# A change to a kernel

A Trainium2 kernel in raw Bass. Each change is traced through the code before it is run; then its result is given, and at the end why.

## The inputs

From the reference program:

~~~python
D_MODEL = 1024
BATCH = 1
SEQ = 512
DEPTH = 2
CHUNK = 64
RET_HEADS = 4
RET_HEAD_DIM = 128
RET_WIDTH = RET_HEADS * RET_HEAD_DIM
RWKV_HEADS = 8
RWKV_HEAD_DIM = 64
RWKV_WIDTH = RWKV_HEADS * RWKV_HEAD_DIM
DECAY_LORA = 64
AAA_LORA = 64
MV_LORA = 32
GATE_LORA = 160
D_FF = 2816
CONV_WIDTH = 3
ROPE_BASE = 10000.0
LN_EPS = 1e-5
RET_NORM_EPS = 1e-6
LNX_EPS = 64e-5
DEEPNORM_ALPHA = (2 * DEPTH) ** 0.25
DEEPNORM_BETA = (8 * DEPTH) ** -0.25
RWKV_SHIFT_WIDTH = 3 * RWKV_WIDTH + DECAY_LORA + AAA_LORA + GATE_LORA
IN_WIDTH = 4 * RET_WIDTH + RWKV_SHIFT_WIDTH + 2 * D_MODEL
kernel_name = 'hybrid_retention_rwkv7_deepnorm'
~~~

The reference program's inputs, by name, type and shape:

~~~text
x: float32 [1, 512, 1024]
w_in: float32 [2, 1024, 5920]
mu_shift: float32 [2, 1824]
w_vres_in: float32 [1, 1024, 32]
mu_vres: float32 [1, 32]
v0: float32 [1, 512]
v2: float32 [1, 32, 512]
w0: float32 [2, 512]
w2: float32 [2, 64, 512]
a0: float32 [2, 512]
a2: float32 [2, 64, 512]
g2: float32 [2, 160, 512]
k_k: float32 [2, 512]
k_a: float32 [2, 512]
r_k: float32 [2, 8, 64]
lnx_g: float32 [2, 512]
lnx_b: float32 [2, 512]
w_ret_o: float32 [2, 512, 1024]
w_rwkv_o: float32 [2, 512, 1024]
w_out: float32 [2, 1024, 1024]
ln1_g: float32 [2, 1024]
ln1_b: float32 [2, 1024]
w_up: float32 [2, 1024, 5632]
conv_w: float32 [2, 3, 2816]
conv_b: float32 [2, 2816]
w_down: float32 [2, 2816, 1024]
ln2_g: float32 [2, 1024]
ln2_b: float32 [2, 1024]
~~~

## The kernel

This version passes the check below. Parts that the changes do not touch are left out, as marked.

~~~python
from contextlib import ExitStack
import concourse.bass as bass
from concourse import mybir
F32 = mybir.dt.float32
F32R = mybir.dt.float32r
ACT = mybir.ActivationFunctionType
ALU = mybir.AluOpType
P = 128
LAYERS = 2
D = 1024
T = 512
KT = D // P
CH = 64
NCH = T // CH
RH = 4
RW_TILES = 4
FF = 2816
FT = FF // P
RING = 3
ALPHA = (2 * LAYERS) ** 0.25
LN_EPS, RET_EPS, LNX_EPS = 1e-5, 1e-6, 64e-5
LOG_DECAY = 0.6065306597126334
U_RET, U_RETV, U_LORA, U_RKV, U_GA, U_GB, U_OUT, U_UP, U_DOWN = 0, 12, 16, 19, 31, 43, 55, 63, 107
UNITS = 129
ALL_UNITS = LAYERS * UNITS
C_MU, C_W0, C_A0, C_V0, C_KK, C_KA, C_RK, C_LXG, C_LXB = 0, 15, 19, 23, 27, 31, 35, 39, 43
C_L1G, C_L1B, C_L2G, C_L2B, C_CW, C_CB, C_SEL = 47, 55, 63, 71, 79, 145, 167
C_LW, C_LG, C_LG2, C_LV = 168, 680, 1192, 1704
NPAR = 2216
K_ID, K_ONE, K_BLK, K_MASK, K_LEV, K_SCAN, K_EPS = 0, 128, 256, 384, 512, 896, 1408
NCONST = 1416
class Count:
    def __init__(self, sem, per_layer, credit=0):
        self.sem, self.per_layer, self.credit = sem, per_layer, credit
        self.base, self.k = credit, 0
    def layer(self, l):
        self.base, self.k = l * self.per_layer + self.credit, 0
    def inc(self, instruction):
        instruction.then_inc(self.sem, 1)
        self.k += 1
    def enter(self, i, each):
        self.saved, self.each = (self.base, self.k), each
        self.base = self.base + self.k + i * each
        self.k = 0
    def leave(self, turns):
        assert self.k == self.each, (self.sem, self.k, self.each)
        self.base, self.k = self.saved[0], self.saved[1] + self.each * turns
    def end(self):
        assert self.k == self.per_layer, (self.sem, self.k, self.per_layer)
    @property
    def now(self):
        return self.base + self.k
def build(nc, x_d, w_d, par_d, const_d, tab_d, out_d):
    with ExitStack() as ctx:
        base = 16512
        def at(name, shape, dt, offset):
            return nc.alloc_sbuf_tensor_at(name, shape, dt, offset=base + offset)
        KB = 1024
        raw = [at(f"raw{s}", [P, 8 * P], F32, s * 4 * KB) for s in range(RING)]
        hi = [at(f"hi{s}", [P, 8 * P], F32R, (12 + s * 4) * KB) for s in range(RING)]
        lo = [at(f"lo{s}", [P, 8 * P], F32R, (24 + s * 4) * KB) for s in range(RING)]
        xh = at("xh", [P, KT, T], F32R, 36 * KB)
        xl = at("xl", [P, KT, T], F32R, 52 * KB)
        o = 68 * KB
        cst = at("cst", [P, NCONST], F32, o)
        o += NCONST * 4
        par = at("par", [P, NPAR], F32, o)
# ... lines 68 to 71 left out
        R = o
        x_sum = at("x_sum", [P, KT, T], F32, R)
# ... lines 74 to 89 left out
        pi = at("pi", [P, 4, T], F32, q + 16 * KB + 8320)
        bon = at("bon", [P, 4, T], F32, q + 24 * KB + 8320)
        q += 32 * KB + 8320
        pc = at("pc", [P, NCH, 4], F32, q)
        nka = at("nka", [P, 4], F32, q + 128)
        q += 160
        tmp = [at(f"tmp{i}", [P, T], F32, q + i * 2 * KB) for i in range(4)]
        q += 8 * KB
        v_first = at("v_first", [P, 4, T], F32, q)
        q += 8 * KB
        assert base + q <= 229344, q
        c0 = R + 16 * KB
        arc = [at(f"arc{b}", [P, 4, 2, CH], F32, c0 + b * 2 * KB) for b in range(2)]
# ... lines 103 to 107 left out
        bkn = [at(f"bkn{b}", [P, T], F32, c1 + (4 + 2 * b) * KB) for b in range(2)]
        xt = [at(f"xt{b}", [CH, T], F32, c1 + (8 + 2 * b) * KB) for b in range(2)]
        xx = at("xx", [CH, T], F32, c1 + 12 * KB)
        z1 = at("z1", [CH, T], F32, c1 + 14 * KB)
        uv = tmp[0]
        ltm, rhs = tmp[1], tmp[2]
        hbd = at("hbd", [P, 4, P], F32, R + 32 * KB + 31840 + 32 * KB + 8320 + 160 + 6 * KB)
        hc = at("hc", [P, 4, CH], F32, R + 32 * KB + 25664)
        ht = at("ht", [P, 4, CH], F32, R + 32 * KB + 25664 + KB)
        yh = at("yh", [P, 4, T], F32R, R + 16 * KB)
        yl = at("yl", [P, 4, T], F32R, R + 24 * KB)
        b0 = R + 32 * KB + 31840
        mh = at("mh", [P, KT, T], F32R, b0)
        ml = at("ml", [P, KT, T], F32R, b0 + 16 * KB)
        ah = at("ah", [P, FT, T], F32R, R + 16 * KB)
        al = at("al", [P, FT, T], F32R, R + 60 * KB)
# ... lines 124 to 128 left out
        ps = ctx.enter_context(nc.psum_tensor("ps", [P, 8, 512], F32))
        def sem(name):
            return ctx.enter_context(nc.semaphore(name))
        raw_loaded = [sem(f"raw_loaded{s}") for s in range(RING)]
        hi_ready, lo_ready, unit_done = sem("hi_ready"), sem("lo_ready"), sem("unit_done")
        const_loaded, x_loaded, par_loaded = sem("const_loaded"), sem("x_loaded"), sem("par_loaded")
        tab_loaded = [sem(f"tab_loaded{i}") for i in range(2)]
        x_hi, x_split = sem("x_hi"), sem("x_split")
# ... lines 137 to 140 left out
        dve = sem("dve_step")
# ... lines 142 to 158 left out
        g_done, g_evac = sem("g_done"), sem("g_evac")
        y_mean, y_cent, y_sq, y_var, y_root, y_aff0, y_aff, y_out, y_hi, y_split = (
            sem(n) for n in ("y_mean", "y_cent", "y_sq", "y_var", "y_root", "y_aff0", "y_aff", "y_out", "y_hi",
                             "y_split"))
        mix_act, mix_sum, mix_hi, mix_split = (
            sem(n) for n in ("mix_act", "mix_sum", "mix_hi", "mix_split"))
        ln_acc, ln_mean, ln_cent, ln_sq, ln_var, ln_root, ln_norm, ln_aff = (
            sem(n) for n in ("ln_acc", "ln_mean", "ln_cent", "ln_sq", "ln_var", "ln_root", "ln_norm", "ln_aff"))
        ff_gate, ff_conv, ff_sig, ff_prod, ff_hi, ff_split = (
            sem(n) for n in ("ff_gate", "ff_conv", "ff_sig", "ff_prod", "ff_hi", "ff_split"))
        out_stored, cleared, chunk_clear = sem("out_stored"), sem("cleared"), sem("chunk_clear")
        gate_pe, gate_ac, gate_dve = sem("pe_gate"), sem("act_gate"), sem("dve_gate")
        ident = cst[:, K_ID:K_ID + P]
        ident64 = cst[0:CH, K_ID:K_ID + CH]
        ones = cst[:, K_ONE:K_ONE + P]
        blk = cst[:, K_BLK:K_BLK + P]
        def over(ap, n):
            return ap.unsqueeze(1).to_broadcast([ap.shape[0], n, ap.shape[1]])
        HALF = (slice(0, T // 2), slice(T // 2, T))
        Z_BANK, T_BANK = (4, 0), (3, 1)
        block = ctx.enter_context(nc.Block())
        @block.sync
        def _(sp):
            sp.dma_start(cst[:, :], const_d).then_inc(const_loaded, 16)
            for s in range(RING):
                sp.dma_start(raw[s][:, :], w_d[0, s]).then_inc(raw_loaded[s], 16)
                if s == 0:
                    sp.dma_start(x_sum[:, :, :], x_d.rearrange("(k p) t -> p k t", p=P)).then_inc(x_loaded, 16)
            with sp.Fori(1, ALL_UNITS // RING) as i:
                group = w_d[bass.ds(i, 1)].rearrange("a s p n -> (a s) p n")
                freed = [sp.snap(3 * i - 2 + s) for s in range(RING)]
                for s in range(RING):
                    sp.wait_ge(lo_ready, freed[s])
                    sp.dma_start(raw[s][:, :], group[s]).then_inc(raw_loaded[s], 16)
            for s in range(2):
                sp.wait_ge(lo_ready, ALL_UNITS - 2 + s)
                sp.dma_start(raw[s][:, :], w_d[ALL_UNITS // RING, s]).then_inc(raw_loaded[s], 16)
            sp.wait_ge(lo_ready, ALL_UNITS + 2)
        @block.gpsimd
        def _(pool):
            def low(s, n, first=False):
                pool.wait_ge(hi_ready, n + 1)
                if not first:
                    pool.wait_ge(unit_done, n - 1)
                nc.gpsimd.tensor_tensor(lo[s][:, :], raw[s][:, :], hi[s][:, :], ALU.subtract).then_inc(lo_ready, 1)
            for s in range(RING):
                low(s, s, True)
            with pool.Fori(1, ALL_UNITS // RING) as i:
                for s in range(RING):
                    low(s, 3 * i + s)
            low(0, ALL_UNITS)
            low(1, ALL_UNITS + 1)
        @block.scalar
        def _(a):
            A = nc.scalar.activation
            def split_x(j, src):
                A(xh[:, j, :], src, ACT.Copy).then_inc(x_hi, 1)
            def split(s, n, turn):
                a.wait_ge(raw_loaded[s], 16 * turn + 16)
                if not isinstance(n, int):
                    a.wait_ge(unit_done, n - 1)
                A(hi[s][:, :], raw[s][:, :], ACT.Copy).then_inc(hi_ready, 1)
            split(0, 0, 0)
            split(1, 1, 0)
            a.wait_ge(x_loaded, 16)
            for j in range(KT):
                split_x(j, x_sum[:, j, :])
            for s, n in ((z_evac, 3), (gate_act, 2), (mix_act, 2), (ff_gate, 2)):
                a.sem_inc(s, n)
            with a.Fori(0, LAYERS) as l:
                u0 = l * UNITS
                t0 = l * (UNITS // RING)
                def unit(k, i=None, each=0):
                    m = k + 2
                    n, turn = u0 + m, t0 + m // RING
                    if i is not None:
                        n, turn = n + i * each, turn + i * (each // RING)
                    split(m % RING, n, turn)
                    a.wait_ge(unit_done, n)
                def gated_wait(s, v):
                    a.wait_ge(s, v)
                    a.sem_inc(gate_ac, 1)
                a.wait_ge(x_split, 16 * l + 8)
                a.dma_start(par[:, :], par_d[bass.ds(l, 1)].rearrange("a p n -> (a p) n")).then_inc(par_loaded, 16)
                for i in range(2):
                    a.dma_start(tab[i][:, :], tab_d[i]).then_inc(tab_loaded[i], 16)
                with a.Fori(0, RH) as h:
                    for part in range(2):
# ... lines 247 to 249 left out
                        A(tmp[part][0:64, :], ps[64:128, part, :], ACT.Copy, scale=scale)
                        A(tmp[part][64:128, :], ps[0:64, part, :], ACT.Copy, scale=scale).then_inc(ret_evac, 1)
                    unit(U_RET + 2, h, 3)
                    a.wait_ge(ret_in, 12 * l + 3 * h + 3)
# ... lines 254 to 262 left out
                for k in range(3):
                    unit(U_LORA + k)
                    A(zl[:, k, 1:T + 1], ps[:, (U_LORA + k) % RING, :], ACT.Copy).then_inc(z_evac, 1)
                with a.Fori(0, RW_TILES) as p:
                    for k, z in enumerate((zr, zk, zv)):
# ... lines 268 to 270 left out
                        a.sem_inc(gate_ac, 1)
                        A(dst, ps[:, (U_RKV + k) % RING, :], ACT.Copy).then_inc(z_evac, 1)
                a.wait_ge(z_shifted, 15 * l + 3)
                A(zl[0:64, 0, 1:T + 1], zl[0:64, 0, 1:T + 1], ACT.Tanh).then_inc(lora_act, 1)
# ... lines 275 to 320 left out
                def stage(c, b):
                    a.sem_inc(gate_ac, 1)
                    for dst, z, off in (
                            (vc[:, :, CH:2 * CH], zv, CH), (bkc[:, :, 0, :], ka_, 0), (bkc[:, :, 1, :], zk, 1),
                            (arc[b][:, :, 0, :], kn, 0), (arc[b][:, :, 1, :], zr, 1)):
                        if isinstance(c, int):
                            src = z[:, :, off + c * CH:off + (c + 1) * CH]
                        else:
                            src = z[:, :, bass.ds(c * CH + off, CH)]
                        A(dst, src, ACT.Copy).then_inc(chunk_in, 1)
                def by_token(k, b):
                    for i, dst in enumerate((vz[b], bkn[b])):
                        a.wait_ge(tr_done, 2 * (8 * l + k) + i + 1)
                        A(dst[:, :], ps[:, (5, 2)[i], :], ACT.Copy).then_inc(tr_evac, 1)
                def z1_copy(k, level):
                    for half in range(2):
                        a.wait_ge(z1_done, 12 * (8 * l + k) + 2 * level + half + 1)
                        A(z1[:, HALF[half]], ps[0:CH, Z_BANK[half], HALF[half]], ACT.Copy).then_inc(z1_ready, 1)
                def rhs_copy(k):
                    a.wait_ge(rhs_done, 8 * l + k + 1)
                    A(rhs[0:CH, :], ps[CH:P, 4, :], ACT.Copy).then_inc(rhs_ready, 1)
                def y_copy(c, k):
                    gated_wait(y_done, 8 * l + k + 1)
                    if isinstance(c, int):
                        dst = zr[:, :, 1 + c * CH:1 + (c + 1) * CH]
                    else:
                        dst = zr[:, :, bass.ds(c * CH + 1, CH)]
                    A(dst, ps[:, 6, 0:4 * CH].rearrange("q (p t) -> q p t", p=4), ACT.Copy).then_inc(y_evac, 1)
# ... lines 349 to 352 left out
                for level in range(1, 6):
                    z1_copy(0, level)
                def chunk(c, b, k, last=False):
                    if not last:
                        a.wait_ge(tr_done, 2 * (8 * l + k) + 2)
# ... lines 358 to 379 left out
                for p in range(4):
                    a.wait_ge(y_var, 4 * l + p + 1)
                    A(tmp[p][:, :], ps[:, 4 + p, :], ACT.Sqrt, scale=1.0 / CH,
                      bias=cst[:, K_EPS + 2:K_EPS + 3]).then_inc(y_root, 1)
                for p in range(4):
                    a.wait_ge(y_aff0, 4 * l + p + 1)
                    A(zr[:, p, 1:T + 1], zr[:, p, 1:T + 1], ACT.Identity, scale=par[:, C_LXG + p:C_LXG + p + 1],
                      bias=par[:, C_LXB + p:C_LXB + p + 1]).then_inc(y_aff, 1)
                for p in range(4):
                    a.wait_ge(y_out, 4 * l + p + 1)
# ... lines 390 to 394 left out
                        A(tmp[k][:, :], ps[:, 1 + k, :], ACT.Sigmoid).then_inc(mix_act, 1)
                    unit(U_GB + 2, m, 3)
                    for k in range(2):
                        gated_wait(mix_sum, 8 * l + 2 * m + k + 3)
                        A(mh[:, bass.ds(2 * m + k, 1), :].rearrange("q a t -> q (a t)"), tmp[k][:, :], ACT.Copy)\
                            .then_inc(mix_hi, 1)
                def norm(n, gamma, beta):
                    for j in range(KT):
                        a.wait_ge(ln_cent, 8 * n + j + 1)
                        if j >= 4:
                            a.wait_ge(ln_var, 8 * n + j - 3)
                        A(tmp[j % 4][:, :], x_sum[:, j, :], ACT.Square).then_inc(ln_sq, 1)
                    a.wait_ge(ln_var, 8 * n + 8)
                    A(tmp[0][:, :], ps[:, 5, :], ACT.Sqrt, scale=1.0 / D, bias=cst[:, K_EPS:K_EPS + 1])\
                        .then_inc(ln_root, 1)
                    for j in range(KT):
                        a.wait_ge(ln_norm, 8 * n + j + 1)
                        A(x_sum[:, j, :], x_sum[:, j, :], ACT.Identity, scale=par[:, gamma + j:gamma + j + 1],
                          bias=par[:, beta + j:beta + j + 1]).then_inc(ln_aff, 1)
                        a.wait_ge(ln_aff, 8 * n + j + 1)
                        split_x(j, x_sum[:, j, :])
                for j in range(KT):
                    unit(U_OUT + j)
                norm(2 * l, C_L1G, C_L1B)
                def ff_pair(b, u, j, i=None):
                    n = 22 * l + j
                    unit(u, i, 6)
                    a.wait_ge(ff_split, n + 1)
                    A(cg[b][:, 2:T + 2], ps[:, u % RING, :], ACT.Copy)
                    a.sem_inc(gate_ac, 1)
                    if isinstance(j, int):
                        w2, cb = par[:, C_CW + 3 * j + 2:C_CW + 3 * j + 3], par[:, C_CB + j:C_CB + j + 1]
                    else:
                        w2, cb = par[:, bass.ds(C_CW + 2 + 3 * j, 1)], par[:, bass.ds(C_CB + j, 1)]
                    A(cc[b][:, :], ps[:, u % RING, :], ACT.Identity, scale=w2, bias=cb).then_inc(ff_gate, 1)
                    unit(u + 1, i, 6)
                    a.wait_ge(ff_conv, n + 1)
                    A(sg[:, :], cc[b][:, :], ACT.Sigmoid).then_inc(ff_sig, 1)
                    gated_wait(ff_prod, n + 3)
                    dst = ah[:, j, :] if isinstance(j, int) else ah[:, bass.ds(j, 1), :].rearrange("q a t -> q (a t)")
                    A(dst, fa[:, :], ACT.Copy).then_inc(ff_hi, 1)
# ... lines 436 to 439 left out
                unit(U_DOWN)
                with a.Fori(0, 6) as i:
                    for k in range(3):
                        unit(U_DOWN + 1 + k, i, 3)
                for k in range(3):
                    unit(U_DOWN + 19 + k)
                norm(2 * l + 1, C_L2G, C_L2B)
            a.wait_ge(ln_aff, 32)
            a.dma_start(out_d.rearrange("(k p) t -> p k t", p=P), x_sum[:, :, :]).then_inc(out_stored, 16)
            a.wait_ge(out_stored, 16)
        @block.vector
        def _(v):
            V = nc.vector
            step = Count(dve, 0)
            step.per_layer = 230
            def do(instruction):
                step.inc(instruction)
            def settle():
                v.wait_ge(dve, step.now)
# ... lines 459 to 461 left out
            for j in range(KT):
                v.wait_ge(x_hi, j + 1)
                V.tensor_tensor(xl[:, j, :], x_sum[:, j, :], xh[:, j, :], ALU.subtract).then_inc(x_split, 1)
            with v.Fori(0, LAYERS) as l:
                step.layer(l)
                u0 = l * UNITS
                for i in range(2):
                    v.wait_ge(tab_loaded[i], 48 * l + 16)
                v.wait_ge(x_split, 16 * l + 8)
                v.sem_inc(gate_dve, 1)
                with v.Fori(0, RH) as h:
                    step.enter(h, 4)
                    for part in range(2):
# ... lines 475 to 479 left out
                        settle()
                        V.tensor_tensor(dst, dst, tmp[part][:, :], ALU.add).then_inc(ret_in, 1)
                    dst = gs[:, bass.ds(h, 1), :].rearrange("q a t -> q (a t)")
                    v.wait_ge(ret_evac, 12 * l + 3 * h + 3)
# ... lines 484 to 491 left out
                def shift(z, first, k, mu):
                    v.wait_ge(z_evac, 15 * l + k + 4)
                    settle_shift(k)
                    do(V.tensor_tensor(tmp[3][:, :], z(first - 1), z(first), ALU.subtract))
                    settle()
                    V.scalar_tensor_tensor(out=z(first), in0=tmp[3][:, :], scalar=mu, in1=z(first), op0=ALU.mult,
                                           op1=ALU.add).then_inc(z_shifted, 1)
                def settle_shift(k):
                    v.wait_ge(z_shifted, 15 * l + k)
# ... lines 501 to 563 left out
                def head_out(h):
                    d = tmp[2 + h % 2]
                    v.wait_ge(o_root, 4 * l + h + 1)
                    do(V.reciprocal(d[:, :], d[:, :]))
                    settle()
                    do(V.tensor_tensor(o_ret[:, h, :], o_ret[:, h, :], d[:, :], ALU.mult))
                    settle()
                    V.tensor_tensor(o_ret[:, h, :], o_ret[:, h, :], gs[:, h, :], ALU.mult).then_inc(o_norm, 1)
                def head_split(h):
                    v.wait_ge(o_hi, 4 * l + h + 1)
                    V.tensor_tensor(ol[:, h, :], o_ret[:, h, :], oh[:, h, :], ALU.subtract).then_inc(o_split, 1)
# ... lines 575 to 609 left out
                def ma_tile(m, k):
                    return ma[:, bass.ds(2 * m + k, 1), :].rearrange("q a t -> q (a t)")
# ... lines 612 to 626 left out
                def heads(ap, b):
                    return ap
                def level_mask(b, level):
                    return over(cst[0:CH, K_LEV + level * CH:K_LEV + (level + 1) * CH], 8)
                def lt(k, b, level):
                    n = 8 * l + k
                    src = am[b][0:CH, :, :, 0:CH].rearrange("q a h t -> q (a h) t")
                    if level:
                        v.wait_ge(z1_done, 12 * n + 2 * level)
                    V.tensor_tensor(ltm[0:CH, :].rearrange("q (h t) -> q h t", h=8), src, level_mask(b, level),
                                    ALU.mult).then_inc(lt_ready, 1)
                def masked(k, b):
                    for par_ in range(2):
                        v.wait_ge(a_done, 2 * (8 * l + k) + par_ + 1)
                        V.tensor_tensor(am[b][:, par_, :, :], ps[:, par_, :].rearrange("q (h t) -> q h t", h=4),
                                        mask, ALU.mult).then_inc(a_masked, 1)
                    v.wait_ge(a_masked, 2 * (8 * l + k) + 2)
# ... lines 644 to 668 left out
                def v_rows(k, b):
                    V.tensor_copy(uv[CH:P, :], vz[b][CH:P, :]).then_inc(vrow_ready, 1)
                def u_copy(k):
                    v.wait_ge(u_done, 8 * l + k + 1)
                    V.tensor_copy(uv[0:CH, :], ps[0:CH, 5, :]).then_inc(u_ready, 1)
# ... lines 674 to 720 left out
                for p in range(4):
                    v.wait_ge(y_mean, 4 * l + p + 1)
                    V.scalar_tensor_tensor(out=zr[:, p, 1:T + 1], in0=ps[:, 2 + p % 2, :], scalar=-1.0 / CH,
                                           in1=zr[:, p, 1:T + 1], op0=ALU.mult, op1=ALU.add).then_inc(y_cent, 1)
                for p in range(4):
                    v.wait_ge(y_root, 4 * l + p + 1)
# ... lines 727 to 737 left out
                for p in range(4):
                    v.wait_ge(y_hi, 4 * l + p + 1)
                    V.tensor_tensor(yl[:, p, :], zr[:, p, 1:T + 1], yh[:, p, :], ALU.subtract).then_inc(y_split, 1)
                v.sem_inc(gate_dve, 1)
                with v.Fori(0, 4) as m:
                    step.enter(m, 2)
                    for k in range(2):
                        v.wait_ge(mix_act, 8 * l + 2 * m + k + 3)
                        v.wait_ge(unit_done, u0 + U_GB + 3 * m + 4)
                        do(V.tensor_tensor(tmp[k][:, :], ps[:, (0, 3)[k], :], tmp[k][:, :], ALU.mult))
                        settle()
                        V.tensor_tensor(tmp[k][:, :], tmp[k][:, :], ma_tile(m, k), ALU.add).then_inc(mix_sum, 1)
                        v.wait_ge(mix_hi, 8 * l + 2 * m + k + 1)
                        j = 2 * m + k
                        V.tensor_tensor(ml[:, bass.ds(j, 1), :].rearrange("q a t -> q (a t)"), tmp[k][:, :],
                                        mh[:, bass.ds(j, 1), :].rearrange("q a t -> q (a t)"), ALU.subtract)\
                            .then_inc(mix_split, 1)
                    step.leave(4)
                def residual(j, bank):
                    xs = x_sum[:, j, :]
                    do(V.scalar_tensor_tensor(out=xs, in0=xh[:, j, :].bitcast(F32), scalar=ALPHA,
                                              in1=ps[:, bank, :], op0=ALU.mult, op1=ALU.add))
                    settle()
                    do(V.scalar_tensor_tensor(out=xs, in0=xl[:, j, :].bitcast(F32), scalar=ALPHA, in1=xs,
                                              op0=ALU.mult, op1=ALU.add))
                    settle()
                    if j == 1:
                        do(V.tensor_tensor(tmp[0][:, :], x_sum[:, 0, :], xs, ALU.add))
                        settle()
                    elif j > 1:
                        ins = V.tensor_tensor(tmp[0][:, :], tmp[0][:, :], xs, ALU.add)
                        if j == KT - 1:
                            ins.then_inc(ln_acc, 1)
                        else:
                            do(ins)
                            settle()
                def norm(n):
                    v.wait_ge(ln_mean, n + 1)
                    for j in range(KT):
                        V.scalar_tensor_tensor(out=x_sum[:, j, :], in0=ps[:, 4, :], scalar=-1.0 / D,
                                               in1=x_sum[:, j, :], op0=ALU.mult, op1=ALU.add).then_inc(ln_cent, 1)
                    v.wait_ge(ln_root, n + 1)
                    do(V.reciprocal(tmp[1][:, :], tmp[0][:, :]))
                    settle()
                    for j in range(KT):
                        V.tensor_tensor(x_sum[:, j, :], x_sum[:, j, :], tmp[1][:, :], ALU.mult).then_inc(ln_norm, 1)
                    for j in range(KT):
                        v.wait_ge(x_hi, 8 * n + j + 9)
                        V.tensor_tensor(xl[:, j, :], x_sum[:, j, :], xh[:, j, :], ALU.subtract).then_inc(x_split, 1)
                v.wait_ge(mix_split, 8 * l + 10)
                for j in range(KT):
                    v.wait_ge(unit_done, u0 + U_OUT + j + 2)
                    residual(j, (j + 4) % 8)
                norm(2 * l)
                v.wait_ge(x_split, 16 * l + 16)
                do(V.memset(cg[0][:, 0:2], 0.0))
                settle()
                def ff_pair(b, u, j, i=None):
                    n = 22 * l + j
                    w = [par[:, C_CW + 3 * j + t:C_CW + 3 * j + t + 1] if isinstance(j, int)
                         else par[:, bass.ds(C_CW + 3 * j + t, 1)] for t in range(2)]
                    v.wait_ge(ff_gate, n + 3)
                    for t in (1, 0):
                        ins = V.scalar_tensor_tensor(out=cc[b][:, :], in0=cg[b][:, t:t + T], scalar=w[t],
                                                     in1=cc[b][:, :], op0=ALU.mult, op1=ALU.add)
                        if t:
                            do(ins)
                            settle()
                        else:
                            ins.then_inc(ff_conv, 1)
                    v.wait_ge(ff_sig, n + 1)
                    do(V.tensor_tensor(cc[b][:, :], cc[b][:, :], sg[:, :], ALU.mult))
                    settle()
                    up = u0 + u + 3 if i is None else u0 + u + 3 + 6 * i
                    v.wait_ge(unit_done, up)
                    V.tensor_tensor(fa[:, :], ps[:, (u + 1) % RING, :], cc[b][:, :], ALU.mult).then_inc(ff_prod, 1)
                    v.wait_ge(ff_hi, n + 1)
                    pick = (lambda z: z[:, j, :] if isinstance(j, int)
                            else z[:, bass.ds(j, 1), :].rearrange("q a t -> q (a t)"))
                    V.tensor_tensor(pick(al), fa[:, :], pick(ah), ALU.subtract).then_inc(ff_split, 1)
                v.sem_inc(gate_dve, 1)
                with v.Fori(0, 7) as i:
                    step.enter(i, 6)
                    for k in range(3):
                        ff_pair(0, U_UP + 2 * k, 3 * i + k, i)
                    step.leave(7)
                ff_pair(0, U_UP + 42, 21)
                v.wait_ge(ff_split, 22 * l + 23)
                v.wait_ge(unit_done, u0 + UNITS + 1)
                for j in range(KT):
                    residual(j, j)
                norm(2 * l + 1)
                step.end()
        @block.tensor
        def _(pe):
            MM = nc.tensor.matmul
            def split_product(out, w, x, k, start, stop, last=None):
                (wh, wl), (xh_, xl_) = w, x
                MM(out, wh, xh_, start=start, stop=False)
                MM(out, wl, xh_, start=False, stop=False)
                ins = MM(out, wh, xl_, start=False, stop=stop)
                if last is not None:
                    ins.then_inc(last, 1)
            pe.wait_ge(const_loaded, 16)
            pe.sem_inc(unit_done, 1)
            with pe.Fori(0, LAYERS) as l:
                u0 = l * UNITS
                def unit_ready(k, i=None, each=0):
                    n = u0 + k + 1
                    pe.wait_ge(lo_ready, n if i is None else n + i * each)
                def dense(k, bank, i=None, each=0, x=None, x_steps=None):
                    unit_ready(k, i, each)
                    s = k % RING
                    for t in range(KT):
                        if x_steps is not None:
                            pe.wait_ge(x_split, x_steps + t + 1)
                        w = [z[:, t * P:(t + 1) * P] for z in (hi[s], lo[s])]
                        split_product(ps[:, bank, :], w, [z[:, t, :] for z in (x or (xh, xl))], t, t == 0,
                                      t == KT - 1, unit_done if t == KT - 1 else None)
                def half_dense(k, i, each, x, banks):
                    unit_ready(k, i, each)
                    s = k % RING
                    for n in range(2):
                        for t in range(4):
                            w = [z[:, (4 * n + t) * P:(4 * n + t + 1) * P] for z in (hi[s], lo[s])]
                            split_product(ps[:, banks[n], :], w, [z[:, t, :] for z in x], t, t == 0, t == 3,
                                          unit_done if n == 1 and t == 3 else None)
                pe.wait_ge(x_split, 16 * l + 8)
                pe.sem_inc(gate_pe, 1)
                with pe.Fori(0, RH) as h:
                    for k in range(3):
                        pe.wait_ge(ret_in, 12 * l + 3 * h + k + 1)
                        dense(U_RET + k, k, h, 3)
                for k in range(4):
                    unit_ready(U_RETV + k)
                    s = (U_RETV + k) % RING
                    for t in range(4):
                        for kk in range(2):
                            kt = 2 * k + kk
# ... lines 877 to 883 left out
                            if last:
                                ins.then_inc(unit_done, 1)
                pe.wait_ge(ret_in, 12 * l + 15)
                for k in range(3):
# ... lines 888 to 919 left out
                def scores(n):
                    h, s = n // 4, n % 4
                    if n < 2:
                        pe.wait_ge(kk_root, 4 * l + 4)
                    else:
                        pe.wait_ge(sc_ready, 16 * l + n - 1)
                    MM(ps[:, 1 + n % 2, 0:T - P * s], qk[:, RH + h, s * P:(s + 1) * P], qk[:, h, s * P:T],
                       start=True, stop=True).then_inc(st_done, 1)
# ... lines 928 to 973 left out
                def wait64(s, value):
                    pe.wait_ge(s, value)
                    pe.sem_inc(gate_pe, 1)
# ... lines 977 to 1006 left out
                def am_of(b, h):
                    return am[b][:, h % 2, h // 2, :]
                def col(h):
                    return slice(H8[h] * CH, (H8[h] + 1) * CH)
# ... lines 1011 to 1025 left out
                def s2(k, b, last):
                    n = 8 * l + k
                    if not last:
                        pe.wait_ge(tr_evac, 2 * n + 3)
                    pe.wait_ge(xt_ready, 12 * n + 12)
                    wait64(rhs_ready, n + 1)
                    for h in range(8):
                        ins = MM(ps[0:CH, 5, h * CH:(h + 1) * CH], xt[b][:, col(h)], rhs[0:CH, col(h)], start=True,
                                 stop=True)
                    ins.then_inc(u_done, 1)
# ... lines 1036 to 1055 left out
                for level in range(6):
                    z1_mm(0, 0, level)
                    if level:
                        t_mm(0, 0, level)
                def chunk(k, b, last=False):
                    nb = 1 - b
                    s1(k, b)
# ... lines 1063 to 1106 left out
                pe.wait_ge(y_root, 4 * l + 4)
                for j in range(KT):
                    dense(U_OUT + j, (j + 4) % 8, x=(mh, ml))
                def norm(n):
                    pe.wait_ge(ln_acc, n + 1)
                    MM(ps[:, 4, :], ones, tmp[0][:, :], start=True, stop=True).then_inc(ln_mean, 1)
                    for j in range(KT):
                        pe.wait_ge(ln_sq, 8 * n + j + 1)
                        MM(ps[:, 5, :], ones, tmp[j % 4][:, :], start=j == 0, stop=j == KT - 1).then_inc(ln_var, 1)
                norm(2 * l)
                pe.wait_ge(x_split, 16 * l + 16)
                def bank_free(k, i):
                    if k % 2:
                        pe.wait_ge(ff_gate, 22 * l + 3 * i + k // 2 + 2)
                    else:
                        pe.wait_ge(ff_prod, 22 * l + 3 * i + k // 2 + 1)
                pe.sem_inc(gate_pe, 1)
                with pe.Fori(0, 7) as i:
                    for k in range(6):
                        bank_free(k, i)
                        dense(U_UP + k, (U_UP + k) % RING, i, 6)
                for k in range(2):
                    bank_free(k, 7)
                    dense(U_UP + 42 + k, k)
                pe.wait_ge(ff_prod, 22 * l + 24)
                def down(u, k, start, stop, i=None):
                    unit_ready(u, i, 3)
                    s = u % RING
                    pick = (lambda z: z[:, k, :] if isinstance(k, int)
                            else z[:, bass.ds(k, 1), :].rearrange("q a t -> q (a t)"))
                    for n in range(8):
                        w = [z[:, n * P:(n + 1) * P] for z in (hi[s], lo[s])]
                        split_product(ps[:, n, :], w, (pick(ah), pick(al)), None, start, stop,
                                      unit_done if n == 7 else None)
                pe.wait_ge(ff_split, 22 * l + 23)
                down(U_DOWN, 0, True, False)
                pe.sem_inc(gate_pe, 1)
                with pe.Fori(0, 6) as i:
                    for k in range(3):
                        down(U_DOWN + 1 + k, 3 * i + k + 1, False, False, i)
                for k in range(3):
                    down(U_DOWN + 19 + k, 19 + k, False, k == 2)
                norm(2 * l + 1)
def _layout(inputs):
    import numpy as np
    f = {k: np.asarray(v) for k, v in inputs.items()}
    zero = np.float32(0)
    def tiles(w, cols):
        sub = w[:, cols]
        k = sub.shape[0] // P
        return sub.reshape(k, P, P).transpose(1, 0, 2).reshape(P, k * P)
    w = np.zeros((ALL_UNITS // RING + 1, RING, P, 8 * P), np.float32)
    flat = w.reshape(-1, P, 8 * P)
    par = np.zeros((LAYERS, P, NPAR), np.float32)
# ... lines 1161 to 1189 left out
        def put(c, a):
            n = a.size // P
            par[l, :, c:c + n] = a.reshape(n, P).T
# ... lines 1193 to 1218 left out
    cst = np.zeros((P, NCONST), np.float32)
# ... lines 1220 to 1229 left out
        low = (e[:, None] // m % 2 == 0) & (e[None, :] // m % 2 == 1)
# ... lines 1231 to 1246 left out
def kernel(**inputs):
# ... lines 1248 to 1251 left out
    w, par = _layout(inputs)
    cst, tab = _constants()
    arrays = {"x_t": np.ascontiguousarray(np.asarray(inputs["x"])[0].T), "weights": w, "params": par,
              "constants": cst, "tables": tab}
    args = [nc.dram_tensor(n, a.shape, F32, kind="ExternalInput").ap() for n, a in arrays.items()]
    args.append(nc.dram_tensor("out_t", (D, T), F32, kind="ExternalOutput").ap())
# ... lines 1258 to 1261 left out
~~~

## The check

Each version is built for the chip and then run in the instruction-level simulator with its race detector on. The run must end, and the outputs must be finite and agree with the reference within bounds. A version can fail by a data race, a semaphore race, a deadlock, NaN or inf, wrong values, a read of memory that it has not written, or a refusal by the build. The simulator fills memory that was never written with NaN and refuses most reads of bytes that still belong to an earlier tile.

## Change 1, to the kernel above

~~~diff
--- before.py
+++ after.py
@@ -162,15 +162,17 @@
                              "y_split"))
         mix_act, mix_sum, mix_hi, mix_split = (
             sem(n) for n in ("mix_act", "mix_sum", "mix_hi", "mix_split"))
-        ln_acc, ln_mean, ln_cent, ln_sq, ln_var, ln_root, ln_norm, ln_aff = (
-            sem(n) for n in ("ln_acc", "ln_mean", "ln_cent", "ln_sq", "ln_var", "ln_root", "ln_norm", "ln_aff"))
+        ln_acc, ln_mean, ln_cent, ln_sq, ln_pair, ln_var, ln_root, ln_norm = (
+            sem(n) for n in ("ln_acc", "ln_mean", "ln_cent", "ln_sq", "ln_pair", "ln_var", "ln_root", "ln_norm"))
         ff_gate, ff_conv, ff_sig, ff_prod, ff_hi, ff_split = (
             sem(n) for n in ("ff_gate", "ff_conv", "ff_sig", "ff_prod", "ff_hi", "ff_split"))
+        down_done, x_whole = sem("down_done"), sem("x_whole")
         out_stored, cleared, chunk_clear = sem("out_stored"), sem("cleared"), sem("chunk_clear")
         gate_pe, gate_ac, gate_dve = sem("pe_gate"), sem("act_gate"), sem("dve_gate")
         ident = cst[:, K_ID:K_ID + P]
         ident64 = cst[0:CH, K_ID:K_ID + CH]
         ones = cst[:, K_ONE:K_ONE + P]
+        spare = cst[:, K_EPS + 4:K_EPS + 5]
         blk = cst[:, K_BLK:K_BLK + P]
         def over(ap, n):
             return ap.unsqueeze(1).to_broadcast([ap.shape[0], n, ap.shape[1]])
@@ -218,6 +220,7 @@
                 if not isinstance(n, int):
                     a.wait_ge(unit_done, n - 1)
                 A(hi[s][:, :], raw[s][:, :], ACT.Copy).then_inc(hi_ready, 1)
+            a.wait_ge(const_loaded, 16)
             split(0, 0, 0)
             split(1, 1, 0)
             a.wait_ge(x_loaded, 16)
@@ -398,24 +401,23 @@
                         gated_wait(mix_sum, 8 * l + 2 * m + k + 3)
                         A(mh[:, bass.ds(2 * m + k, 1), :].rearrange("q a t -> q (a t)"), tmp[k][:, :], ACT.Copy)\
                             .then_inc(mix_hi, 1)
-                def norm(n, gamma, beta):
+                def norm(n, beta):
                     for j in range(KT):
                         a.wait_ge(ln_cent, 8 * n + j + 1)
                         if j >= 4:
-                            a.wait_ge(ln_var, 8 * n + j - 3)
+                            a.wait_ge(ln_var, 4 * n + j // 2 - 1)
                         A(tmp[j % 4][:, :], x_sum[:, j, :], ACT.Square).then_inc(ln_sq, 1)
-                    a.wait_ge(ln_var, 8 * n + 8)
+                    A(spare, cst[:, K_EPS:K_EPS + 1], ACT.Sqrt)
+                    a.wait_ge(ln_var, 4 * n + 4)
                     A(tmp[0][:, :], ps[:, 5, :], ACT.Sqrt, scale=1.0 / D, bias=cst[:, K_EPS:K_EPS + 1])\
                         .then_inc(ln_root, 1)
                     for j in range(KT):
                         a.wait_ge(ln_norm, 8 * n + j + 1)
-                        A(x_sum[:, j, :], x_sum[:, j, :], ACT.Identity, scale=par[:, gamma + j:gamma + j + 1],
-                          bias=par[:, beta + j:beta + j + 1]).then_inc(ln_aff, 1)
-                        a.wait_ge(ln_aff, 8 * n + j + 1)
-                        split_x(j, x_sum[:, j, :])
+                        A(xh[:, j, :], x_sum[:, j, :], ACT.Identity, bias=par[:, beta + j:beta + j + 1])\
+                            .then_inc(x_hi, 1)
                 for j in range(KT):
                     unit(U_OUT + j)
-                norm(2 * l, C_L1G, C_L1B)
+                norm(2 * l, C_L1B)
                 def ff_pair(b, u, j, i=None):
                     n = 22 * l + j
                     unit(u, i, 6)
@@ -443,10 +445,12 @@
                         unit(U_DOWN + 1 + k, i, 3)
                 for k in range(3):
                     unit(U_DOWN + 19 + k)
-                norm(2 * l + 1, C_L2G, C_L2B)
-            a.wait_ge(ln_aff, 32)
-            a.dma_start(out_d.rearrange("(k p) t -> p k t", p=P), x_sum[:, :, :]).then_inc(out_stored, 16)
-            a.wait_ge(out_stored, 16)
+                norm(2 * l + 1, C_L2B)
+            out = out_d.rearrange("(k p) t -> p k t", p=P)
+            for j in range(0, KT, 2):
+                a.wait_ge(x_whole, j + 2)
+                a.dma_start(out[:, j:j + 2, :], x_sum[:, j:j + 2, :]).then_inc(out_stored, 16)
+            a.wait_ge(out_stored, 64)
         @block.vector
         def _(v):
             V = nc.vector
@@ -753,13 +757,15 @@
                                         mh[:, bass.ds(j, 1), :].rearrange("q a t -> q (a t)"), ALU.subtract)\
                             .then_inc(mix_split, 1)
                     step.leave(4)
+                def carry():
+                    for j in range(KT):
+                        do(V.tensor_tensor(x_sum[:, j, :], xh[:, j, :].bitcast(F32), xl[:, j, :].bitcast(F32),
+                                           ALU.add))
+                    settle()
                 def residual(j, bank):
                     xs = x_sum[:, j, :]
-                    do(V.scalar_tensor_tensor(out=xs, in0=xh[:, j, :].bitcast(F32), scalar=ALPHA,
-                                              in1=ps[:, bank, :], op0=ALU.mult, op1=ALU.add))
-                    settle()
-                    do(V.scalar_tensor_tensor(out=xs, in0=xl[:, j, :].bitcast(F32), scalar=ALPHA, in1=xs,
-                                              op0=ALU.mult, op1=ALU.add))
+                    do(V.scalar_tensor_tensor(out=xs, in0=xs, scalar=ALPHA, in1=ps[:, bank, :], op0=ALU.mult,
+                                              op1=ALU.add))
                     settle()
                     if j == 1:
                         do(V.tensor_tensor(tmp[0][:, :], x_sum[:, 0, :], xs, ALU.add))
@@ -771,24 +777,42 @@
                         else:
                             do(ins)
                             settle()
-                def norm(n):
+                def norm(n, gamma, beta):
                     v.wait_ge(ln_mean, n + 1)
+                    def pair(i):
+                        v.wait_ge(ln_sq, 8 * n + 2 * i + 2)
+                        t, u = tmp[2 * i % 4], tmp[2 * i % 4 + 1]
+                        V.tensor_tensor(t[:, :], t[:, :], u[:, :], ALU.add).then_inc(ln_pair, 1)
                     for j in range(KT):
                         V.scalar_tensor_tensor(out=x_sum[:, j, :], in0=ps[:, 4, :], scalar=-1.0 / D,
                                                in1=x_sum[:, j, :], op0=ALU.mult, op1=ALU.add).then_inc(ln_cent, 1)
+                        if j in (3, 5):
+                            pair((j - 3) // 2)
+                    pair(2)
+                    pair(3)
                     v.wait_ge(ln_root, n + 1)
                     do(V.reciprocal(tmp[1][:, :], tmp[0][:, :]))
                     settle()
+                    v.wait_ge(ln_cent, 8 * n + 8)
+                    def low(j):
+                        v.wait_ge(x_hi, 8 * n + j + 9)
+                        V.scalar_tensor_tensor(out=xl[:, j, :], in0=x_sum[:, j, :],
+                                               scalar=par[:, beta + j:beta + j + 1], in1=xh[:, j, :],
+                                               op0=ALU.add, op1=ALU.subtract).then_inc(x_split, 1)
                     for j in range(KT):
-                        V.tensor_tensor(x_sum[:, j, :], x_sum[:, j, :], tmp[1][:, :], ALU.mult).then_inc(ln_norm, 1)
-                    for j in range(KT):
-                        v.wait_ge(x_hi, 8 * n + j + 9)
-                        V.tensor_tensor(xl[:, j, :], x_sum[:, j, :], xh[:, j, :], ALU.subtract).then_inc(x_split, 1)
+                        V.scalar_tensor_tensor(out=x_sum[:, j, :], in0=x_sum[:, j, :],
+                                               scalar=par[:, gamma + j:gamma + j + 1], in1=tmp[1][:, :],
+                                               op0=ALU.mult, op1=ALU.mult).then_inc(ln_norm, 1)
+                        if j >= 2:
+                            low(j - 2)
+                    low(KT - 2)
+                    low(KT - 1)
                 v.wait_ge(mix_split, 8 * l + 10)
+                carry()
                 for j in range(KT):
                     v.wait_ge(unit_done, u0 + U_OUT + j + 2)
                     residual(j, (j + 4) % 8)
-                norm(2 * l)
+                norm(2 * l, C_L1G, C_L1B)
                 v.wait_ge(x_split, 16 * l + 16)
                 do(V.memset(cg[0][:, 0:2], 0.0))
                 settle()
@@ -823,11 +847,19 @@
                     step.leave(7)
                 ff_pair(0, U_UP + 42, 21)
                 v.wait_ge(ff_split, 22 * l + 23)
-                v.wait_ge(unit_done, u0 + UNITS + 1)
+                carry()
                 for j in range(KT):
+                    if j < KT - 1:
+                        v.wait_ge(down_done, 7 * l + j + 1)
+                    else:
+                        v.wait_ge(unit_done, u0 + UNITS + 1)
                     residual(j, j)
-                norm(2 * l + 1)
+                norm(2 * l + 1, C_L2G, C_L2B)
                 step.end()
+            v.wait_ge(x_split, 16 * LAYERS + 8)
+            for j in range(KT):
+                V.tensor_tensor(x_sum[:, j, :], xh[:, j, :].bitcast(F32), xl[:, j, :].bitcast(F32), ALU.add)\
+                    .then_inc(x_whole, 1)
         @block.tensor
         def _(pe):
             MM = nc.tensor.matmul
@@ -862,12 +894,10 @@
                             w = [z[:, (4 * n + t) * P:(4 * n + t + 1) * P] for z in (hi[s], lo[s])]
                             split_product(ps[:, banks[n], :], w, [z[:, t, :] for z in x], t, t == 0, t == 3,
                                           unit_done if n == 1 and t == 3 else None)
-                pe.wait_ge(x_split, 16 * l + 8)
-                pe.sem_inc(gate_pe, 1)
                 with pe.Fori(0, RH) as h:
                     for k in range(3):
                         pe.wait_ge(ret_in, 12 * l + 3 * h + k + 1)
-                        dense(U_RET + k, k, h, 3)
+                        dense(U_RET + k, k, h, 3, x_steps=16 * l if k == 0 else None)
                 for k in range(4):
                     unit_ready(U_RETV + k)
                     s = (U_RETV + k) % RING
@@ -1110,21 +1140,19 @@
                 def norm(n):
                     pe.wait_ge(ln_acc, n + 1)
                     MM(ps[:, 4, :], ones, tmp[0][:, :], start=True, stop=True).then_inc(ln_mean, 1)
-                    for j in range(KT):
-                        pe.wait_ge(ln_sq, 8 * n + j + 1)
-                        MM(ps[:, 5, :], ones, tmp[j % 4][:, :], start=j == 0, stop=j == KT - 1).then_inc(ln_var, 1)
+                    for i in range(4):
+                        pe.wait_ge(ln_pair, 4 * n + i + 1)
+                        MM(ps[:, 5, :], ones, tmp[2 * i % 4][:, :], start=i == 0, stop=i == 3).then_inc(ln_var, 1)
                 norm(2 * l)
-                pe.wait_ge(x_split, 16 * l + 16)
                 def bank_free(k, i):
                     if k % 2:
                         pe.wait_ge(ff_gate, 22 * l + 3 * i + k // 2 + 2)
                     else:
                         pe.wait_ge(ff_prod, 22 * l + 3 * i + k // 2 + 1)
-                pe.sem_inc(gate_pe, 1)
                 with pe.Fori(0, 7) as i:
                     for k in range(6):
                         bank_free(k, i)
-                        dense(U_UP + k, (U_UP + k) % RING, i, 6)
+                        dense(U_UP + k, (U_UP + k) % RING, i, 6, x_steps=16 * l + 8 if k == 0 else None)
                 for k in range(2):
                     bank_free(k, 7)
                     dense(U_UP + 42 + k, k)
@@ -1144,8 +1172,14 @@
                 with pe.Fori(0, 6) as i:
                     for k in range(3):
                         down(U_DOWN + 1 + k, 3 * i + k + 1, False, False, i)
-                for k in range(3):
-                    down(U_DOWN + 19 + k, 19 + k, False, k == 2)
+                for n in range(8):
+                    for k in range(3):
+                        u = U_DOWN + 19 + k
+                        if n == 0:
+                            unit_ready(u)
+                        w = [z[:, n * P:(n + 1) * P] for z in (hi[u % RING], lo[u % RING])]
+                        done = unit_done if n == 7 else down_done if k == 2 else None
+                        split_product(ps[:, n, :], w, (ah[:, 19 + k, :], al[:, 19 + k, :]), None, False, k == 2, done)
                 norm(2 * l + 1)
 def _layout(inputs):
     import numpy as np
~~~

### Trace

1. The diff, in order.
 - Semaphores: `ln_aff` goes; `ln_pair`, `down_done`, `x_whole` come. `spare` is cst column 1412.
 - ACT start: waits `const_loaded`.
 - ACT `norm`: `ln_var` counts 4 per norm, a dummy Sqrt writes `spare`, and one Identity writes `xh`.
 - Output: four DMAs, waited at 64.
 - DVE: `carry()` rebuilds `x_sum` from `xh + xl`; `residual` drops to one fused op plus the sum into `tmp[0]`; `norm` gains `pair` and `low`.
 - DVE after the FF part: carry, then per-bank waits on `down_done`; a final sum increments `x_whole`.
 - PE: two `x_split` gates become `x_steps`; the variance takes 4 matmuls; the last three down units run bank-outer.

2. Step count. The old residual made 2 `do` per tile for 8 tiles, which is 16, plus 6 sums. The new one makes 8, plus 8 in `carry`, plus 6 sums. The total is unchanged, so `per_layer = 230` still holds.

3. Variance chain. `pair(0)` needs `ln_sq` 8n+2 and sits after centring j=3; squares 0 and 1 need only `ln_cent` 8n+2. Square 4 rewrites `tmp[0]` after `ln_var` 4n+1, square 6 rewrites `tmp[2]` after 4n+2. `pair(2)` needs squares 4 and 5, which wait on pair 0's matmul. `pair(3)` needs 6 and 7, which wait on pair 1's. No cycle forms. The Sqrt into `tmp[0]` waits for 4n+4, when the last matmul has read its source.

4. Normalisation. Does `low(j)` read an unfinished `x_sum[j]`? It waits `x_hi` 8n+j+9, which ACT raises only after `ln_norm` 8n+j+1. The first scaling waits `ln_cent` 8n+8. Both close. Could the par reload overtake DVE's new gamma and beta reads? The par DMA waits `x_split` 16l+8, raised by the last `low` of the preceding norm.

5. Staged x. Layer 0 starts at `x_split` 8, and each norm adds 8. `x_steps=16*l` ends at 16l+8 for t=7, and `16*l + 8` ends at 16l+16, the removed values. Bank 0, the first written, was last read by a residual before `ln_acc`. Fine.

6. `spare`: 1412 is below NCONST 1416, and ACT now waits for the constant DMA, so the write follows the load. Printed code uses K_EPS and K_EPS+2; `_constants` is left out.

7. Last three down units. Ring: units 126, 127, 128 take slots 0, 1, 2. The split of 128 waits `unit_done` u0+127, which is unit 125 done, and ACT does that split before waiting for unit 126. All three become ready, so there is no deadlock. `unit_done` rises three times at n=7, ending at u0+130, the value DVE awaits for j=7. `down_done` rises 7 times per layer, matching `7 * l + j + 1`. DVE reads bank j only after its last matmul, while PE is on later banks.

8. That leaves SBUF. Formerly DVE waited `unit_done` u0+130 before any residual, so PE had finished every read of `ah` and `al`. Now residual(1) runs after `down_done` 7l+2, with banks 2 to 7 still to accumulate. Do its writes touch `al`? It writes `x_sum` (R to R+16 KiB) and `tmp[0]`. `ah` starts at R+16 KiB, so `x_sum` is clear.

9. `tmp[0]` against `al`, in bytes. `al` starts at R + 60 KiB = R+61440 and holds 22 × 2048 = 45056 bytes per partition, ending at R+106496. Its tile 21 spans R+104448 to R+106496. `tmp[i]` lies at q + 2i KiB, where q has advanced by `32 * KB + 8320` and by 160. The start of q is in left-out lines, but `hbd` is written as R + 32 KB + 31840 + 32 KB + 8320 + 160 + 6 KB. These are the same increments plus three tmps, and `uv`, `ltm`, `rhs` are tmp 0, 1, 2, so `hbd` is `tmp[3]`. Then `tmp[0]` starts at R + 32768 + 31840 + 32768 + 8320 + 160 = R+105856 and ends at R+107904. The overlap with `al[:, 21, :]` is 640 bytes, its last 160 columns.

10. Does any line close this? For k=2 and n=2..7, PE runs `MM(out, wh, xl_)` with `al[:, 21, :]`. DVE, released by `down_done` at n=1, runs residual(1): `tensor_tensor(tmp[0], x_sum[0], xs, ALU.add)`. It has waited neither on unit 128's `unit_done` nor on anything else that follows PE's n=2..7 reads. Residuals 2 to 6 rewrite `tmp[0]` while banks 3 to 7 remain. The architecture page of the Trainium skill says the engines run in parallel and synchronise only through semaphores, so nothing orders the write against these reads. The last 160 columns could also take the running sum in place of the low part, but the unordered access comes first.

11. First carry, in the attention part. It runs after `mix_split` 8l+10. DVE has by then waited for all GB units and for `mix_hi` 8l+8, so `ma` and tmp reads are finished. U_OUT reads `mh` and `ml` at b0, away from `x_sum`. For that residual, `tmp[0]` overlaps neither `mh` nor `ml`, which end at R+97376. Clean.

12. Output. `x_split` reaches 8+32=40, the awaited value; four DMAs give 64, and only the full total is waited on. Clean.

13. Weighing. The semaphore counts, ring and norm chains hold. The fault is the early residual in the FF half: its write to `tmp[0]` meets PE's pending reads of `al[:, 21, :]`, unordered in layer 0 already. It depends on q starting at b0, which the `hbd` offset supports strongly. The forecast is a data race.

Verdict before the run: it fails with a data race (chance of passing: 6 in 100).

### Result

The version failed with a data race.

~~~text
RaceCondition: Single-core race (core 0)
WRITE(tmp0_82) without proper synchronization with prior op READ(al_109) which is PE instruction #4568, but this WRITE is only synchronized with PE instructions through #4559.
Prior Instruction I-6602 :  PE Matmult out=[dt.float32@ps_set+1024:[[4096, 128], [1, 512]]] in=[dt.float32r@al_109_set+10752:[[11264, 128], [1, 512]], dt.float32r@hi2_54_set+256:[[1024, 128], [1, 128]]] start_tensor_calc=False stop_tensor_calc=True tile_size=(128, 128) tile_position=(0, 0)  update:S[down_done]++1
Current Instruction I-3506 : DVE TensorTensor wait:S[dve_step]>=R[DVE_tmp_3503] out=[dt.float32@tmp0_82_set:[[512, 128], [1, 512]]] in=[dt.float32@x_sum_64_set:[[4096, 128], [1, 512]], dt.float32@x_sum_64_set+512:[[4096, 128], [1, 512]]] op=AluOpType.add  update:S[dve_step]++1
~~~

## Trying a fix

Steps 9 and 10 found this fault: PE #4568 reads `al_109` at +10752, tile 21, while the add into `tmp0_82` is ordered only through #4559. The running sum needs bytes outside `al`. By step 9's layout `tmp[1]` starts at R+107904, past the end at R+106496, so the early residuals can stay.

~~~diff
--- before.py
+++ after.py
@@ -769,8 +769,8 @@
                     settle()
                     if j == 1:
-                        do(V.tensor_tensor(tmp[0][:, :], x_sum[:, 0, :], xs, ALU.add))
+                        do(V.tensor_tensor(tmp[1][:, :], x_sum[:, 0, :], xs, ALU.add))
                         settle()
                     elif j > 1:
-                        ins = V.tensor_tensor(tmp[0][:, :], tmp[0][:, :], xs, ALU.add)
+                        ins = V.tensor_tensor(tmp[1][:, :], tmp[1][:, :], xs, ALU.add)
                         if j == KT - 1:
                             ins.then_inc(ln_acc, 1)
@@ -1140,5 +1140,5 @@
                 def norm(n):
                     pe.wait_ge(ln_acc, n + 1)
-                    MM(ps[:, 4, :], ones, tmp[0][:, :], start=True, stop=True).then_inc(ln_mean, 1)
+                    MM(ps[:, 4, :], ones, tmp[1][:, :], start=True, stop=True).then_inc(ln_mean, 1)
                     for i in range(4):
                         pe.wait_ge(ln_pair, 4 * n + i + 1)
~~~

`tmp[1]` misses `al` by 1408 bytes, and its earlier mix reads are covered by `mix_split` and `mix_hi`. Square 1 rewrites it only after `ln_cent`, which follows `ln_mean`; square 0 writes `tmp[0]` only after `ln_acc`, hence after unit 128. Counts stay. The FF scratch buffers sit in left-out lines, but the last `ff_split` wait likely covers them. A second fault hidden by the first is the remaining risk. Chance of passing: 87 in 100.

The patched version passed the check.

The patched version passed, so the new address for the running sum removes the shared bytes and adds no wait. It cures the fault and gives up nothing of the change; it was not run on a chip. The forecast guessed at FF scratch placed in left-out lines; the run reported no conflict there but does not print the addresses. The three edits were tested only together.

## Why change 1 failed

The deciding rule is the Trainium skill's, on its architecture page: engines run in parallel and synchronise only through semaphores. Before the change, `v.wait_ge(unit_done, u0 + UNITS + 1)` ahead of every FF residual protected the overlapping bytes. They are truly shared, so a chip could feed running sums into the remaining banks as low parts (not run).

The trace in hindsight. The forecast was right. Steps 8 to 10 decided it: they followed the early release to residual(1) and compared the bytes it writes with `al`. Step 9 inferred the start of q, which is left out, from the `hbd` formula; the reported `tmp0` and `al` pair settles that they overlap, and the pass with the sum in `tmp[1]` agrees with the inferred layout. Step 6 leaned on `_constants`. The patched version keeps the early residuals and the new counts, which supports steps 2 to 7 and 12 in the simulator.

To carry over. When one wait for a whole phase is split into per-bank waits, list every buffer the released code writes, scratch included, and compare its byte range with the operands that the unfinished matmuls still read, using the fixed offsets rather than the names.
